# A change to a kernel

A Trainium2 kernel in raw Bass. Each change is traced through the code before it is run; then its result is given, and at the end why.

## The inputs

From the reference program:

~~~python
D_MODEL = 1024
BATCH = 1
SEQ = 512
DEPTH = 1
DEC_BATCH = 1
DEC_SEQ = 1024
PAST_LEN = 128
A_WIDTH = D_MODEL
A_GROUPS = 8
A_GROUP_CH = A_WIDTH // A_GROUPS
CHUNK = 128
HEAD_DIM = 128
N_Q_HEADS = D_MODEL // HEAD_DIM
N_KV_HEADS = 2
WINDOW = 128
BLOCK = 128
ROPE_THETA = 10000.0
Q_W = N_Q_HEADS * HEAD_DIM
KV_W = N_KV_HEADS * HEAD_DIM
IN_W = 2 * A_WIDTH + Q_W + 2 * KV_W + 2 * D_MODEL
SPLITS = (A_WIDTH, 2 * A_WIDTH, 2 * A_WIDTH + Q_W, 2 * A_WIDTH + Q_W + KV_W,
          2 * A_WIDTH + Q_W + 2 * KV_W, 2 * A_WIDTH + Q_W + 2 * KV_W + D_MODEL)
N_GROUPS = 4
EXPERTS_PER_GROUP = 8
N_EXPERTS = N_GROUPS * EXPERTS_PER_GROUP
TOP_K = 2
D_EXPERT = 512
MOE_BLOCK = 128
EPS = 1e-6
NEG = -1e30
kernel_name = "hybrid_sgmlp_swa_hmoe_encoder"
_drawn_inputs = setup_inputs
def setup_inputs(seed: int = 0) -> dict:
    key = jax.random.key(seed)
    ks = jax.random.split(key, 24)
    f32 = jnp.float32
    L = DEPTH
    def nrm(k, shape, scale):
        return jax.random.normal(k, shape, f32) * scale
    def gain(k, shape):
        return 1.0 + 0.01 * jax.random.normal(k, shape, f32)
    return {
        "x_prompt": nrm(ks[0], (BATCH, SEQ, D_MODEL), 1.0),
        "x_sample": nrm(ks[1], (DEC_BATCH, DEC_SEQ, D_MODEL), 1.0),
        "norm_mix_g": gain(ks[2], (L, D_MODEL)),
        "w_in": nrm(ks[3], (L, D_MODEL, IN_W), D_MODEL ** -0.5),
        "norm_v_g": gain(ks[4], (L, A_WIDTH)),
        "w_spatial": nrm(ks[5], (L, A_GROUPS, CHUNK, CHUNK), CHUNK ** -0.5),
        "b_spatial": 1.0 + nrm(ks[6], (L, A_GROUPS, CHUNK), 0.02),
        "q_norm_g": gain(ks[7], (L, HEAD_DIM)),
        "k_norm_g": gain(ks[8], (L, HEAD_DIM)),
        "sink": nrm(ks[9], (L, N_Q_HEADS), 0.5),
        "w_proj_a": nrm(ks[10], (L, A_WIDTH, D_MODEL), A_WIDTH ** -0.5),
        "w_proj_b": nrm(ks[11], (L, Q_W, D_MODEL), Q_W ** -0.5),
        "w_out": nrm(ks[12], (L, D_MODEL, D_MODEL), D_MODEL ** -0.5),
        "norm_ffn_g": gain(ks[13], (L, D_MODEL)),
        "w_router_group": nrm(ks[14], (L, D_MODEL, N_GROUPS), D_MODEL ** -0.5),
        "b_router_group": nrm(ks[15], (L, N_GROUPS), 0.01),
        "w_router_expert": nrm(ks[16], (L, D_MODEL, N_EXPERTS), D_MODEL ** -0.5),
        "b_router_expert": nrm(ks[17], (L, N_EXPERTS), 0.01),
        "w_gate_e": nrm(ks[18], (L, N_EXPERTS, D_MODEL, D_EXPERT), D_MODEL ** -0.5),
        "w_up_e": nrm(ks[19], (L, N_EXPERTS, D_MODEL, D_EXPERT), D_MODEL ** -0.5),
        "w_down_e": nrm(ks[20], (L, N_EXPERTS, D_EXPERT, D_MODEL), D_EXPERT ** -0.5),
    }
def setup_inputs(seed=0):
    import zlib
    import numpy as np
    out = dict(_drawn_inputs(seed))
    spreads = {}
    factors = {'norm_mix_g': 2.896,
     'norm_v_g': 4.546,
     'b_spatial': 3.83,
     'q_norm_g': 8.0,
     'k_norm_g': 8.0,
     'sink': 8.0,
     'norm_ffn_g': 2.959,
     'b_router_group': 26.302,
     'b_router_expert': 3.642}
    for name, (base, spread) in spreads.items():
        noise = np.random.default_rng([zlib.crc32(name.encode()), seed]).standard_normal(out[name].shape)
        drawn = base * np.exp(spread * noise) if base else spread * noise
        out[name] = __import__('jax').numpy.asarray(drawn.astype(out[name].dtype))
    for name, factor in factors.items():
        out[name] = (out[name] * factor).astype(out[name].dtype)
    return out
~~~

## The kernel

This version passes the check below. Parts that the changes do not touch are left out, as marked.

~~~python
from contextlib import ExitStack
import numpy as np
import concourse.bass as bass
from concourse import mybir
F32 = mybir.dt.float32
F32R = mybir.dt.float32r
I32 = mybir.dt.int32
ALU = mybir.AluOpType
ACT = mybir.ActivationFunctionType
AX_X = mybir.AxisListType.X
P = 128
D = 1024
KT = D // P
HD = 128
NH, NKV = 8, 2
REP = NH // NKV
S_PROMPT, S_SAMPLE = 512, 1024
T = S_PROMPT + S_SAMPLE
G = 512
NG = T // G
GT = G // P
NT = T // P
# ... lines 23 to 31 stand in the diff
U0, V0, Q0, K0, VA0, GA0, GB0 = 0, 1024, 2048, 3072, 3328, 3584, 4608
PANELS = [("w_in", K0, 256), ("w_in", VA0, 256), ("w_in", Q0, 512), ("w_in", Q0 + 512, 512),
          ("w_in", GB0, 512), ("w_in", GB0 + 512, 512), ("w_proj_b", 0, 512), ("w_proj_b", 512, 512),
          ("w_in", V0, 512), ("w_in", V0 + 512, 512), ("w_in", U0, 512), ("w_in", U0 + 512, 512),
          ("w_in", GA0, 512), ("w_in", GA0 + 512, 512), ("w_proj_a", 0, 512), ("w_proj_a", 512, 512),
# ... lines 37 to 41 left out
NRAW = 3
NU = NH * GT
SCALE = float(HD) ** -0.5
def mixers(nc, a):
    with ExitStack() as ctx:
        base = nc.sbuf_base + (-nc.sbuf_base) % 64
        arena = {"at": base}
        def place(name, shape, dt, at=None):
# ... lines 50 to 88 left out
        junk, _ = place("junk", [P, D], F32, T2)
# ... lines 90 to 92 left out
        ident, _ = place("ident", [P, P], F32)
# ... lines 94 to 100 left out
        half, _ = place("half", [P, 8], F32)
# ... lines 102 to 110 left out
        aux = [ctx.enter_context(nc.psum_tensor(f"aux{i}", [P, 512], F32)) for i in range(4)]
        def sem(name):
            return ctx.enter_context(nc.semaphore(name))
        raw_in = [sem(f"raw_in{i}") for i in range(NRAW)]
        w_hi_done, w_split, out_ready = sem("w_hi_done"), sem("w_split"), sem("out_ready")
        const_in, const_set, ws_in, ws_ps, ws_done = sem("const_in"), sem("const_set"), sem("ws_in"), sem("ws_ps"), sem("ws_done")
        x_in, xh_in, table_in, bsp_in, x2_in = sem("x_in"), sem("xh_in"), sem("table_in"), sem("bsp_in"), sem("x2_in")
# ... lines 118 to 131 left out
        x2_done, y_out = sem("x2_done"), sem("y_out")
        pool_step, dve_step, settled = sem("pool_step"), sem("dve_step"), sem("settled")
        def quarter(i):
            p, q = divmod(i % QPG, NQ)
            name, c, n = PANELS[p]
            src = a[name][256 * q:256 * q + 256, c:c + n].rearrange("(k p) c -> p k c", p=P)
            buf = raw[i % NRAW][:, 0:2 * n].rearrange("p (k c) -> p k c", k=2)
            return src, buf, w_hi[p % 2][:, 2 * q:2 * q + 2, 0:n], w_lo[p % 2][:, 2 * q:2 * q + 2, 0:n]
        with nc.Block() as block:
            @block.sync
            def _(sp):
                sp.dma_start(ident, a["ident"]).then_inc(const_in, 16)
                sp.dma_start(g_mix, a["norm_mix_g"]).then_inc(const_in, 16)
                for i in range(NRAW):
                    src, buf, _, _ = quarter(i)
# ... lines 147 to 150 left out
                with sp.Fori(0, NG) as g:
                    for i in range(QPG):
                        sp.wait_ge(w_split, g * QPG + (i + 1))
                        src, buf, _, _ = quarter(i + NRAW)
                        sp.dma_start(buf, src).then_inc(raw_in[(i + NRAW) % NRAW], 16)
                sp.wait_ge(w_split, NG * QPG + 1)
                src, buf, _, _ = quarter(NRAW)
                sp.dma_start(buf, src).then_inc(raw_in[0], 16)
            @block.tensor
            def _(pe):
# ... lines 161 to 173 left out
                def transpose_h(g, k, ahead):
                    bank = take(k % 4, g, hT_done, KT, ahead * KT + k + 1)
                    for t in range(GT):
                        mm = pe.transpose(bank[:, t * P:(t + 1) * P], xn[:, t, k * P:(k + 1) * P], ident)
                    mm.then_inc(hT_ps, 1)
                def transpose_halo(g, ahead):
                    for b in range(2):
                        bank = take(b, g, hx_done, 2, 2 * ahead + b + 1)
                        for k in range(4):
                            c = (4 * b + k) * P
                            mm = pe.transpose(bank[:, k * P:(k + 1) * P], xh[:, c:c + P], ident)
# ... lines 185 to 615 left out
            def _(pool):
# ... lines 617 to 625 left out
                    def link():
                        counted["n"] += 1
                        return g * PER_BODY + (base + counted["n"])
# ... lines 629 to 644 left out
                with pool.Fori(0, NG) as g:
# ... lines 646 to 695 left out
                    for c in range(KT):
# ... lines 697 to 699 left out
                        if c >= 4:
                            pool.wait_ge(tanh_a, g * KT + (c - 3))
                            settle()
                            pool.tensor_scalar(sga[:, c - 4, :], sga[:, c - 4, :], 0.5, 0.5, ALU.mult, ALU.add).then_inc(sga_ready, 1)
                    for c in range(4, KT):
                        pool.wait_ge(tanh_a, g * KT + (c + 1))
                        settle()
                        pool.tensor_scalar(sga[:, c, :], sga[:, c, :], 0.5, 0.5, ALU.mult, ALU.add).then_inc(sga_ready, 1)
                    for c in range(KT):
                        pool.wait_ge(ya_gated, g * KT + (c + 1))
                        pool.tensor_tensor(tmp[c % 2], tmp[c % 2], sgb[:, c, :], ALU.add).then_inc(m_ready, 1)
# ... lines 711 to 713 left out
                    pool.dma_start(x2, a["x_all"][bass.ds(g * G, G), :].rearrange("(t p) d -> p t d", p=P)).then_inc(x2_in, 16)
                    load_group(g + 1, g * G + G, g * G + 2 * G)
                    pool.wait_ge(ssx_ready, g * 5 + 10)
                    rms(rsx[:, 0:5], ssx[:, 0:5], 5, D, link).then_inc(rsx_ready, 1)
                    for t in range(GT):
                        pool.wait_ge(x2_done, g * 8 + (8 + 4 + t + 1))
                        settle()
                        for dst in (a["y"], a["x2s"]):
# ... lines 722 to 747 stand in the diff
        prod = sb("r_prod", [P, NT, NE])
        esel, s8 = sb("r_esel", [P, NT, EPG]), sb("r_s8", [P, NT, EPG])
        oh = [sb(f"r_oh{k}", [P, NT, EPG]) for k in range(2)]
        m = [sb(f"r_m{k}", [P, NT]) for k in range(2)]
        dif, ratio, den = sb("r_dif", [P, NT]), sb("r_ratio", [P, NT]), sb("r_den", [P, NT])
        A = [sb(f"r_A{k}", [P, NT, NE]) for k in range(2)]
# ... lines 754 to 843 stand in the diff
                act.activation(ratio, dif, ACT.Exp).then_inc(ratio_done, 1)
            @block.vector
            def _(dve):
                n = [0]
                def link(ins):
                    n[0] += 1
                    ins.then_inc(step, 1)
                    dve.wait_ge(step, n[0])
                def over(ap, n_):
                    return ap.unsqueeze(2).to_broadcast([P, NT, n_])
                def across(ap):
                    return ap.unsqueeze(1).to_broadcast([P, NT, ap.shape[-1]])
                dve.memset(zero, 0.0).then_inc(zero_set, 1)
                dve.memset(onesr, 1.0)
# ... lines 858 to 870 stand in the diff
                    link(dve.tensor_reduce(top, vals, AX_X, ALU.max))
                    link(dve.tensor_tensor(scratch, vals, over(top, width), ALU.is_equal))
                    link(dve.scalar_tensor_tensor(out=scratch, in0=scratch, scalar=-100.0, in1=across(cst[:, 0, 0:width]),
                                                  op0=ALU.mult, op1=ALU.add))
# ... lines 875 to 877 left out
                dve.tensor_tensor(s4, gl, over(gmax, N_GROUPS), ALU.subtract).then_inc(gsub_ready, 1)
# ... lines 879 to 885 left out
                dve.tensor_tensor(dif, m[1], m[0], ALU.subtract).then_inc(dif_ready, 1)
# ... lines 887 to 891 left out
                dve.sem_inc(A_ready, 1)
                dve.wait_ge(eg_done, 1)
                link(dve.reduce_sum(gsum, eg, AX_X))
                link(dve.reciprocal(gp, gsum))
# ... lines 896 to 964 stand in the diff
        xT = sb("e_xT", [P, KT, P])
        th, hid, hidT = sb("e_th", [P, DE]), sb("e_hid", [P, DE]), sb("e_hidT", [P, DE // P, P])
        yo = sb("e_yo", [P, D])
# ... lines 968 to 976 stand in the diff
        ss_done, rs_done, shifted, pstep, settled = (
            sem("e_ss_done"), sem("e_rs_done"), sem("e_shifted"), sem("e_pstep"), sem("e_settled"))
# ... lines 979 to 1015 stand in the diff
                pe.wait_ge(const_in, 32)
                def turn_x(i):
                    pe.wait_ge(x_in, (i + 1) * 16)
                    for b in range(2):
                        for k in range(4):
                            c = (4 * b + k) * P
                            mm = pe.transpose(ps_x[b][:, k * P:(k + 1) * P], xg[:, c:c + P], ident)
                        mm.then_inc(x_ps, 1)
                def gate_up(i):
                    pe.wait_ge(xT_done, i * 2 + 2)
                    for w, ps, w_in, done in ((wg, ps_g, wg_in, g_ps), (wu, ps_u, wu_in, u_ps)):
                        for k in range(KT):
                            if k % 4 == 0:
                                pe.wait_ge(w_in[k // 4], (i + 1) * 16)
                            mm = pe.matmul(ps[:], xT[:, k, :], w[:, k, :], start=(k == 0), stop=(k == KT - 1))
                            if k % 4 == 3:
                                mm.then_inc(done, 1)
                def down(i):
                    pe.wait_ge(hidT_done, i + 1)
                    for k in range(DE // P):
                        if k % 2 == 0:
                            pe.wait_ge(wd_in[k // 2], (i + 1) * 16)
                        for h in range(2):
                            mm = pe.matmul(ps_y[h][:], hidT[:, k, :], wd[:, k, h * 512:(h + 1) * 512], start=(k == 0),
# ... lines 1040 to 1042 left out
                def turn_hidden(i):
                    pe.wait_ge(hid_done, i + 1)
                    for k in range(DE // P):
                        mm = pe.transpose(ps_h[:, k * P:(k + 1) * P], hid[:, k * P:(k + 1) * P], ident)
# ... lines 1047 to 1085 left out
            def _(dve):
# ... lines 1087 to 1095 left out
                def glu(i):
# ... lines 1097 to 1099 left out
                    dve.wait_ge(u_ps, i * 2 + 2)
                    dve.scalar_tensor_tensor(out=hid, in0=th, scalar=hrs2, in1=ps_u[:], op0=ALU.mult, op1=ALU.mult).then_inc(hid_done, 1)
                def weigh(i):
                    dve.wait_ge(y_ps, i * 2 + 6)
                    dve.wait_ge(shifted, i + 1)
                    for h in range(2):
                        dve.tensor_scalar(yo[:, h * 512:(h + 1) * 512], ps_y[h][:], prv[:, 1:2], None, ALU.mult).then_inc(yo_done, 1)
# ... lines 1107 to 1112 left out
                    weigh(i - 1)
                weigh(n - 1)
            @block.gpsimd
            def _(pool):
# ... lines 1117 to 1131 stand in the diff
                    pool.indirect_dma_start(xg, None, a["x2s"], bass.IndirectOffsetOnAxis(ap=nxt[:, 0:1].bitcast(I32), axis=0)).then_inc(x_in, 16)
                def root(i, link):
                    pool.wait_ge(ss_done, i + 1)
                    pool.sem_inc(settled, 1)
                    pool.tensor_scalar(ms, ss, 1.0 / D, EPS, ALU.mult, ALU.add).then_inc(pstep, 1)
                    pool.wait_ge(pstep, link(1))
                    pool.tensor_tensor(rs, ms, half, ALU.pow).then_inc(pstep, 1)
                    pool.wait_ge(pstep, link(2))
                    pool.sem_inc(settled, 1)
                    pool.tensor_scalar(hrs, rs, 0.5, 1.0, ALU.mult, ALU.mult).then_inc(pstep, 1)
                    pool.wait_ge(pstep, link(3))
                    pool.tensor_tensor(hrs2, hrs, rs, ALU.mult).then_inc(rs_done, 1)
# ... lines 1144 to 1171 stand in the diff
                    pool.wait_ge(yo_done, i * 2 + 2)
                    pool.sem_inc(settled, 1)
# ... lines 1174 to 1180 stand in the diff
                scatter()
                pool.wait_ge(y_out, n * 16 + 16)
_WEIGHTS = ["norm_mix_g", "w_in", "norm_v_g", "w_spatial", "b_spatial", "q_norm_g", "k_norm_g", "sink", "w_proj_a",
            "w_proj_b", "w_out", "norm_ffn_g", "w_router_group", "b_router_group", "w_router_expert",
            "b_router_expert", "w_gate_e", "w_up_e", "w_down_e"]
def tables():
    half = HD // 2
# ... lines 1188 to 1192 left out
    for g in range(NG + 1):
        start = max(g - 1, 0) * G
        length = S_PROMPT if g == 0 else S_SAMPLE
        for t in range(5):
            ang = (start + t * P + np.arange(P)).astype(np.float32)[:, None] * inv[None, :]
            rope[g, :, t, 0], rope[g, :, t, 1] = np.cos(ang), np.sin(ang)
# ... lines 1199 to 1209 stand in the diff
    import concourse.bacc as bacc
    from concourse.bass_utils import run_bass_kernel_spmd
    xp, xs = np.asarray(x_prompt)[0], np.asarray(x_sample)[0]
    w = {name: np.asarray(weights[name])[0] for name in _WEIGHTS}
# ... lines 1214 to 1221 left out
    nc = bacc.Bacc("TRN2", target_bir_lowering=False, num_devices=1, dynamic_dma_scratch_size=4096)
    a = {}
    for name in arrays:
        arrays[name] = np.ascontiguousarray(arrays[name])
# ... lines 1226 to 1237 stand in the diff
~~~

## The check

Each version is built for the chip and then run in the instruction-level simulator with its race detector on. The run must end, and the outputs must be finite and agree with the reference within bounds. A version can fail by a data race, a semaphore race, a deadlock, NaN or inf, wrong values, a read of memory that it has not written, or a refusal by the build. The simulator fills memory that was never written with NaN and refuses most reads of bytes that still belong to an earlier tile. The race detector takes semaphore waits and drains, with what follows from them, as order. Queue order serves between TensorE's matmuls and transposes, except in the row-tile case below; on another engine it does not order a compute instruction's write after an earlier compute instruction's read, whatever the distance. It also counts as data races, when nothing orders them, two engines on one PSUM bank and 32-partition quadrant, reads included; two matmuls from different row tiles of one tiling mode into one bank and quadrant; and two Pool instructions in which different Q7 cores both read or both write the same 16 partitions, the cores being counted from each operand's start partition. A wait on an engine's compute instruction covers its earlier compute instructions. Most reads of SBUF or PSUM bytes last written under another tensor's name are refused, padding included.

## Change 1, to the kernel above

~~~diff
--- before.py
+++ after.py
@@ -23,9 +23,9 @@
 N_GROUPS, EPG = 4, 8
 NE = N_GROUPS * EPG
 DE = 512
-CAP = T
 MAXB = 2 * T // P + NE
 NTAB = MAXB + 8
+TW = 3
 EPS = 1e-6
 NEG = -1e30
 BIG = 3e38
@@ -722,26 +722,28 @@
                             pool.dma_start(dst[bass.ds(g * G + t * P, P), :], x2[:, t, :]).then_inc(y_out, 16)
                     pool.wait_ge(y_out, g * 2 * GT * 16 + 2 * GT * 16)
                 assert counted["n"] == PER_BODY, counted
-def route(nc, a):
+def route(nc, a, held):
     with ExitStack() as ctx:
         def sb(name, shape, dt=F32):
             return ctx.enter_context(nc.sbuf_tensor(name, shape, dt))[...]
         def sem(name):
             return ctx.enter_context(nc.semaphore(name))
+        NR = N_GROUPS + NE
+        NX = NT // 2
         x = sb("r_x", [P, NT, D])
         junk = sb("r_junk", [P, D])
-        h2T = sb("r_h2T", [P, 2, KT, G])
-        w_r = sb("r_w", [P, KT, N_GROUPS + NE])
-        bias = sb("r_bias", [P, N_GROUPS + NE])
+        xT = sb("r_xT", [P, 4, KT, P])
+        w_r = sb("r_w", [P, KT, NR])
+        bias = sb("r_bias", [P, NR])
         g_ffn = sb("r_g", [P, KT])
         ident, upper, ones = sb("r_ident", [P, P]), sb("r_upper", [P, P]), sb("r_ones", [P, P])
-        cst = sb("r_cst", [P, 2, EPG + NE])
-        ids = sb("r_ids", [P, NT], I32)
-        pad = sb("r_pad", [P, CAP * NE // P, 2])
+        cst = sb("r_cst", [P, 2, EPG])
+        row = sb("r_row", [P, P])
+        ids, pad_id = sb("r_ids", [P, NT]), sb("r_pad_id", [P, 1])
         zero = sb("r_zero", [P, D])
-        half = sb("r_half", [P, NT])
+        half = sb("r_half", [P, GT])
         ss, rs = sb("r_ss", [P, NT]), sb("r_rs", [P, NT])
-        logits = sb("r_logits", [P, NT, N_GROUPS + NE])
+        logits = sb("r_logits", [P, NT, NR])
         gmax, gsum, gp = sb("r_gmax", [P, NT]), sb("r_gsum", [P, NT]), sb("r_gp", [P, NT])
         s4, eg, ohg = sb("r_s4", [P, NT, N_GROUPS]), sb("r_eg", [P, NT, N_GROUPS]), sb("r_ohg", [P, NT, N_GROUPS])
         pick = sb("r_pick", [P, NT])
@@ -754,90 +756,112 @@
         Asum = sb("r_Asum", [P, NT, NE])
         cum = sb("r_cum", [P, NT + 1, NE])
         pos = sb("r_pos", [P, NT, NE])
+        gate, value = sb("r_gate", [P, 2, NT]), sb("r_value", [P, 2, NT])
         dest_f, dest = sb("r_dest_f", [P, 2, NT]), sb("r_dest", [P, 2, NT], I32)
-        ent = sb("r_ent", [P, 2, NT, 2])
-        nb_i, nb = sb("r_nb_i", [1, NE], I32), sb("r_nb", [1, NE])
-        pend = sb("r_pend", [1, NE])
-        onesr = sb("r_onesr", [1, NE])
-        bi = sb("r_bi", [1, NTAB])
-        cmp_, cmpe = sb("r_cmp", [1, NTAB, NE]), sb("r_cmpe", [1, NTAB, NE])
-        be, bs, bb = sb("r_be", [1, NTAB]), sb("r_bs", [1, NTAB]), sb("r_bb", [1, NTAB])
-        new = sb("r_new", [1, NTAB])
-        tab = sb("r_tab", [1, 4, NTAB], I32)
+        part_i, blk_i = sb("r_part_i", [P, 2, NT], I32), sb("r_blk_i", [P, 2, NT], I32)
+        part, blk = sb("r_part", [P, 2, NT]), sb("r_blk", [P, 2, NT])
+        in_part = sb("r_in_part", [P, 2 * NT, P])
+        in_blk = sb("r_in_blk", [P, 2 * NT, NTAB])
+        carried = sb("r_carried", [P, 2 * NT, 2, NTAB])
+        nb_i, nb = sb("r_nb_i", [P, NE], I32), sb("r_nb", [P, NE])
+        pend, first = sb("r_pend", [P, NE]), sb("r_first", [P, NE])
+        onesr = sb("r_onesr", [P, NE])
+        before, starts = sb("r_before", [P, NE]), sb("r_starts", [P, NE])
+        be, bs = sb("r_be", [P, 1]), sb("r_bs", [P, 1])
+        tabT = sb("r_tabT", [P, TW], I32)
         bank = [ctx.enter_context(nc.psum_tensor(f"r_ps{i}", [P, 512], F32)) for i in range(8)]
-        const_in, x_in, zero_set, set_done, ids_done, pads_out, slots_set = (
-            sem("r_const_in"), [sem(f"r_x_in{i}") for i in range(NG)], sem("r_zero_set"), sem("r_set_done"),
-            sem("r_ids_done"), sem("r_pads_out"), sem("r_slots_set"))
-        sq_done, rs_done, t_ps, t_done, l_ps, l_done = (
-            sem("r_sq_done"), sem("r_rs_done"), sem("r_t_ps"), sem("r_t_done"), sem("r_l_ps"), sem("r_l_done"))
+        ident_in, const_in, x_in, zero_set, set_done, wr_done, pads_out = (
+            sem("r_ident_in"), sem("r_const_in"), [sem(f"r_x_in{i}") for i in range(NX)], sem("r_zero_set"),
+            sem("r_set_done"), sem("r_wr_done"), sem("r_pads_out"))
+        sq_done, rs_done, x_ps, xT_act, xT_dve, l_ps = (
+            sem("r_sq_done"), sem("r_rs_done"), sem("r_x_ps"), sem("r_xT_act"), sem("r_xT_dve"), sem("r_l_ps"))
         gsub_ready, eg_done, dif_ready, ratio_done, A_ready, rank_ps = (
             sem("r_gsub_ready"), sem("r_eg_done"), sem("r_dif_ready"), sem("r_ratio_done"), sem("r_A_ready"), sem("r_rank_ps"))
-        step, pstep, ent_ready, tab_ready, list_out, tab_out = (
-            sem("r_step"), sem("r_pstep"), sem("r_ent_ready"), sem("r_tab_ready"), sem("r_list_out"), sem("r_tab_out"))
+        step, pstep, half_ready, carried_ready, part_ready, slots_ps, tab_ready, tab_out = (
+            sem("r_step"), sem("r_pstep"), sem("r_half_ready"), sem("r_carried_ready"), sem("r_part_ready"),
+            sem("r_slots_ps"), sem("r_tab_ready"), sem("r_tab_out"))
         with nc.Block() as block:
             @block.sync
             def _(sp):
-                for dst, name in ((ident, "ident"), (g_ffn, "norm_ffn_g"), (upper, "upper")):
-                    sp.dma_start(dst, a[name]).then_inc(const_in, 16)
+                def load_x(i):
+                    sp.dma_start(x[:, 2 * i:2 * i + 2, :],
+                                 a["x2s"][2 * i * P:(2 * i + 2) * P, :].rearrange("(t p) d -> p t d", p=P)).then_inc(x_in[i], 16)
+                sp.dma_start(ident, a["ident"]).then_inc(ident_in, 16)
+                load_x(0)
+                sp.dma_start(g_ffn, a["norm_ffn_g"]).then_inc(const_in, 16)
                 sp.dma_start(w_r[:, :, 0:N_GROUPS], a["w_router_group"].rearrange("(k p) c -> p k c", p=P)).then_inc(const_in, 16)
                 sp.dma_start(w_r[:, :, N_GROUPS:], a["w_router_expert"].rearrange("(k p) c -> p k c", p=P)).then_inc(const_in, 16)
+                load_x(1)
                 sp.dma_start(bias[:, 0:N_GROUPS], a["b_router_group"].to_broadcast([P, N_GROUPS])).then_inc(const_in, 16)
                 sp.dma_start(bias[:, N_GROUPS:], a["b_router_expert"].to_broadcast([P, NE])).then_inc(const_in, 16)
-                sp.dma_start(cst, a["counts"].to_broadcast([P, 2 * (EPG + NE)]).rearrange("p (a b) -> p a b", a=2)).then_inc(const_in, 16)
-                sp.dma_start(bi, a["blocks"]).then_inc(const_in, 16)
-                for r in range(NG):
-                    sp.dma_start(x[:, r * GT:(r + 1) * GT, :],
-                                 a["x2s"][r * G:(r + 1) * G, :].rearrange("(t p) d -> p t d", p=P)).then_inc(x_in[r], 16)
+                for i in range(2, NX):
+                    load_x(i)
+                sp.dma_start(upper, a["upper"]).then_inc(const_in, 16)
+                sp.dma_start(cst, a["counts"].to_broadcast([P, 2 * EPG]).rearrange("p (a b) -> p a b", a=2)).then_inc(const_in, 16)
+                sp.dma_start(row, a["row"].to_broadcast([P, P])).then_inc(const_in, 16)
+                sp.dma_start(ids, a["ids"]).then_inc(const_in, 16)
                 sp.wait_ge(zero_set, 1)
                 for dst in (a["y"], a["x2s"]):
                     sp.dma_start(dst[T:T + P, :], zero).then_inc(pads_out, 16)
                 sp.wait_ge(tab_ready, 1)
-                sp.dma_start(a["table"], tab).then_inc(tab_out, 16)
+                sp.dma_start(a["table"].rearrange("o (n c) -> (o n) c", c=TW), tabT[0:NTAB, :]).then_inc(tab_out, 16)
                 sp.wait_ge(tab_out, 16)
+                sp.dma_start(held["tab"], a["table"]).then_inc(held["tab_in"], 16)
+                sp.wait_ge(held["tab_in"], 16)
+                e = sp.value_load(held["tab"][0:1, 0:1], min_val=0, max_val=NE - 1)
+                for w in ("g", "u", "d"):
+                    load_weights(sp, a, held, w, e, None, None)
                 sp.wait_ge(pads_out, 32)
             @block.tensor
             def _(pe):
-                pe.wait_ge(const_in, 9 * 16)
-                def transposes(r, k):
-                    pe.wait_ge(x_in[r], 16)
-                    n = r * KT + k
-                    if n >= 4:
-                        pe.wait_ge(t_done, n - 3)
-                    for t in range(GT):
-                        mm = pe.transpose(bank[n % 4][:, t * P:(t + 1) * P], x[:, r * GT + t, k * P:(k + 1) * P], ident)
-                    mm.then_inc(t_ps, 1)
-                def products(r):
-                    pe.wait_ge(t_done, (r + 1) * KT)
-                    for t in range(GT):
-                        for k in range(KT):
-                            mm = pe.matmul(bank[4 + r][:, 64 * t:64 * t + N_GROUPS + NE], h2T[:, r % 2, k, t * P:(t + 1) * P],
-                                           w_r[:, k, :], start=(k == 0), stop=(k == KT - 1))
+                def turn(t):
+                    pe.wait_ge(x_in[t // 2], 16)
+                    for b in range(2):
+                        if t >= 2:
+                            pe.wait_ge((xT_act, xT_dve)[b], t - 1)
+                        ps = bank[2 * (t % 2) + b]
+                        for k in range(4):
+                            c = (4 * b + k) * P
+                            mm = pe.transpose(ps[:, k * P:(k + 1) * P], x[:, t, c:c + P], ident)
+                        mm.then_inc(x_ps, 1)
+                def product(t):
+                    for k in range(KT):
+                        if k % 4 == 0:
+                            pe.wait_ge((xT_act, xT_dve)[k // 4], t + 1)
+                        c = 64 * (t % GT)
+                        mm = pe.matmul(bank[4 + t // GT][:, c:c + NR], xT[:, t % 4, k, :], w_r[:, k, :],
+                                       start=(k == 0), stop=(k == KT - 1))
                     mm.then_inc(l_ps, 1)
-                for r in range(NG):
-                    for k in range(KT):
-                        transposes(r, k)
-                    products(r)
+                pe.wait_ge(ident_in, 16)
+                turn(0)
+                pe.wait_ge(wr_done, 1)
+                for t in range(NT):
+                    if t + 1 < NT:
+                        turn(t + 1)
+                    product(t)
                 pe.wait_ge(A_ready, 1)
                 pe.wait_ge(set_done, 1)
+                pe.wait_ge(const_in, 9 * 16)
                 flat = Asum.rearrange("p t e -> p (t e)")
-                pe.matmul(bank[0][:, 0:NT * NE], upper, flat, start=True, stop=True)
                 pe.matmul(bank[1][:, 0:NT * NE], ones, flat, start=True, stop=True).then_inc(rank_ps, 1)
+                pe.matmul(bank[0][:, 0:NT * NE], upper, flat, start=True, stop=True).then_inc(rank_ps, 1)
+                pe.wait_ge(carried_ready, 2)
+                for i in range(2 * NT):
+                    pe.wait_ge(part_ready, i + 1)
+                    mm = pe.matmul(bank[2][:, 0:2 * NTAB], in_part[:, i, :], carried[:, i, :, :].rearrange("p c b -> p (c b)"),
+                                   start=(i == 0), stop=(i == 2 * NT - 1))
+                mm.then_inc(slots_ps, 1)
             @block.scalar
             def _(act):
-                act.wait_ge(const_in, 9 * 16)
-                for r in range(NG):
-                    act.wait_ge(x_in[r], 16)
-                    for k in range(KT):
-                        n = r * KT + k
-                        act.wait_ge(t_ps, n + 1)
-                        if r == 2 and k == 0:
-                            act.wait_ge(l_ps, 1)
-                        act.activation(h2T[:, r % 2, k, :], bank[n % 4][:], ACT.Copy, scale=g_ffn[:, k:k + 1]).then_inc(t_done, 1)
-                        if k % 2:
-                            t = r * GT + k // 2
-                            if t:
-                                act.wait_ge(sq_done, t)
-                            act.activation(junk, x[:, t, :], ACT.Square, accum_out=ss[:, t:t + 1]).then_inc(sq_done, 1)
+                for t in range(NT):
+                    act.wait_ge(x_ps, 2 * t + 1)
+                    if t >= 4:
+                        act.wait_ge(l_ps, t - 3)
+                    act.activation(xT[:, t % 4, 0:4, :], bank[2 * (t % 2)][:].rearrange("p (k q) -> p k q", k=4),
+                                   ACT.Copy).then_inc(xT_act, 1)
+                    if t:
+                        act.wait_ge(sq_done, t)
+                    act.activation(junk, x[:, t, :], ACT.Square, accum_out=ss[:, t:t + 1]).then_inc(sq_done, 1)
                 act.wait_ge(gsub_ready, 1)
                 act.activation(eg, s4, ACT.Exp).then_inc(eg_done, 1)
                 act.wait_ge(dif_ready, 1)
@@ -858,13 +882,22 @@
                 dve.memset(cum[:, 0, :], 0.0)
                 dve.memset(ones, 1.0).then_inc(set_done, 1)
                 dve.wait_ge(set_done, 1)
-                dve.wait_ge(const_in, 9 * 16)
-                dve.wait_ge(rs_done, 1)
+                for t in range(NT):
+                    if t == 1:
+                        dve.wait_ge(const_in, 9 * 16)
+                        dve.tensor_tensor(w_r, w_r, g_ffn.unsqueeze(2).to_broadcast([P, KT, NR]), ALU.mult).then_inc(wr_done, 1)
+                    dve.wait_ge(x_ps, 2 * t + 2)
+                    if t >= 4:
+                        dve.wait_ge(l_ps, t - 3)
+                    dve.tensor_copy(xT[:, t % 4, 4:8, :], bank[2 * (t % 2) + 1][:].rearrange("p (k q) -> p k q", k=4)).then_inc(xT_dve, 1)
+                link(dve.tensor_scalar(pad_id, ids[:, 0:1], float(T), None, ALU.add))
                 for r in range(NG):
-                    dve.wait_ge(l_ps, r + 1)
-                    for t in range(GT):
-                        ins = dve.scalar_tensor_tensor(out=logits[:, r * GT + t, :], in0=bank[4 + r][:, 64 * t:64 * t + N_GROUPS + NE],
-                                                       scalar=rs[:, r * GT + t:r * GT + t + 1], in1=bias, op0=ALU.mult, op1=ALU.add)
+                    dve.wait_ge(rs_done, r + 1)
+                    dve.wait_ge(l_ps, (r + 1) * GT)
+                    for i in range(GT):
+                        t = r * GT + i
+                        ins = dve.scalar_tensor_tensor(out=logits[:, t, :], in0=bank[4 + r][:, 64 * i:64 * i + NR],
+                                                       scalar=rs[:, t:t + 1], in1=bias, op0=ALU.mult, op1=ALU.add)
                 link(ins)
                 gl, el = logits[:, :, 0:N_GROUPS], logits[:, :, N_GROUPS:]
                 def first_max(vals, width, top, scratch, onehot):
@@ -896,69 +929,75 @@
                 dve.wait_ge(ratio_done, 1)
                 link(dve.tensor_scalar(den, ratio, 1.0, None, ALU.add))
                 link(dve.reciprocal(den, den))
-                link(dve.tensor_tensor(ent[:, 0, :, 1], gp, den, ALU.mult))
-                dve.wait_ge(ids_done, 1)
-                for k in range(2):
-                    dve.tensor_copy(ent[:, k, :, 0].bitcast(I32), ids)
-                link(dve.tensor_tensor(ent[:, 1, :, 1], ent[:, 0, :, 1], ratio, ALU.mult))
+                link(dve.tensor_tensor(gate[:, 0, :], gp, den, ALU.mult))
+                link(dve.tensor_tensor(gate[:, 1, :], gate[:, 0, :], ratio, ALU.mult))
                 dve.wait_ge(rank_ps, 1)
                 for t in range(NT):
                     link(dve.tensor_tensor(cum[:, t + 1, :], bank[1][:, t * NE:(t + 1) * NE], cum[:, t, :], ALU.add))
+                link(dve.tensor_scalar(nb_i, cum[:, NT, :], float(P - 1), None, ALU.add))
+                link(dve.tensor_scalar(nb_i, nb_i, 7, None, ALU.arith_shift_right))
+                link(dve.tensor_copy(nb, nb_i))
+                link(dve.tensor_tensor_scan(pend, onesr, nb, 0.0, ALU.mult, ALU.add))
+                link(dve.tensor_scalar(before, pend, ids[:, 0:1], None, ALU.is_le))
+                link(dve.reduce_sum(be, before, AX_X))
+                link(dve.tensor_tensor(starts, before, pend, ALU.mult))
+                link(dve.tensor_reduce(bs, starts, AX_X, ALU.max))
+                dve.tensor_scalar(tabT[:, 0:1], be, float(NE - 1), None, ALU.min)
+                dve.tensor_tensor(tabT[:, 1:2], bs, ids[:, 0:1], ALU.is_equal)
+                link(dve.tensor_copy(tabT[:, 2:3], pend[:, NE - 1:NE]))
+                dve.sem_inc(tab_ready, 1)
+                link(dve.tensor_tensor(first, pend, nb, ALU.subtract))
+                dve.wait_ge(rank_ps, 2)
                 link(dve.tensor_tensor(pos, bank[0][:, 0:NT * NE].rearrange("p (t e) -> p t e", t=NT), cum[:, 0:NT, :], ALU.add))
-                link(dve.tensor_tensor(pos, pos, across(cst[:, 0, EPG:]), ALU.add))
+                link(dve.scalar_tensor_tensor(out=pos, in0=across(first), scalar=float(P), in1=pos, op0=ALU.mult, op1=ALU.add))
                 for k in range(2):
                     link(dve.tensor_tensor(prod, A[k], pos, ALU.mult))
                     link(dve.reduce_sum(dest_f[:, k, :], prod, AX_X))
-                dve.tensor_copy(dest, dest_f).then_inc(ent_ready, 1)
-                link(dve.tensor_scalar(nb_i, cum[0:1, NT, :], float(P - 1), None, ALU.add))
-                link(dve.tensor_scalar(nb_i, nb_i, 7, None, ALU.arith_shift_right))
-                link(dve.tensor_copy(nb, nb_i))
-                link(dve.tensor_tensor_scan(pend, onesr, nb, 0.0, ALU.mult, ALU.add))
-                link(dve.tensor_tensor(cmp_, pend.unsqueeze(1).to_broadcast([1, NTAB, NE]),
-                                       bi.unsqueeze(2).to_broadcast([1, NTAB, NE]), ALU.is_le))
-                link(dve.reduce_sum(be, cmp_, AX_X))
-                link(dve.tensor_tensor(cmpe, cmp_, pend.unsqueeze(1).to_broadcast([1, NTAB, NE]), ALU.mult))
-                link(dve.tensor_reduce(bs, cmpe, AX_X, ALU.max))
-                link(dve.tensor_scalar(be, be, float(NE - 1), None, ALU.min))
-                link(dve.tensor_tensor(bb, bi, bs, ALU.subtract))
-                link(dve.tensor_tensor(new, bi, bs, ALU.is_equal))
-                link(dve.tensor_scalar(bb, bb, float(P), None, ALU.mult))
-                link(dve.scalar_tensor_tensor(out=bb, in0=be, scalar=float(CAP), in1=bb, op0=ALU.mult, op1=ALU.add))
-                link(dve.tensor_scalar(bb, bb, float(NE * CAP - P), None, ALU.min))
-                dve.tensor_copy(tab[:, 0, :], be)
-                dve.tensor_copy(tab[:, 1, :], bb)
-                dve.tensor_copy(tab[:, 3, :], new)
-                link(dve.tensor_copy(tab[:, 2, :], pend[:, NE - 1:NE].to_broadcast([1, NTAB])))
-                dve.sem_inc(tab_ready, 1)
+                link(dve.tensor_copy(dest, dest_f))
+                dve.tensor_scalar(part_i, dest, P - 1, None, ALU.bitwise_and)
+                link(dve.tensor_scalar(blk_i, dest, 7, None, ALU.arith_shift_right))
+                dve.tensor_copy(blk, blk_i)
+                link(dve.tensor_copy(part, part_i))
+                link(dve.tensor_tensor(value, ids.unsqueeze(1).to_broadcast([P, 2, NT]), part, ALU.subtract))
+                link(dve.tensor_scalar(value, value, float(-T), None, ALU.add))
+                link(dve.tensor_tensor(in_blk, blk.rearrange("p k t -> p (k t)").unsqueeze(2).to_broadcast([P, 2 * NT, NTAB]),
+                                       row[:, 0:NTAB].unsqueeze(1).to_broadcast([P, 2 * NT, NTAB]), ALU.is_equal))
+                for c, what in ((0, value), (1, gate)):
+                    dve.tensor_tensor(carried[:, :, c, :], in_blk,
+                                      what.rearrange("p k t -> p (k t)").unsqueeze(2).to_broadcast([P, 2 * NT, NTAB]),
+                                      ALU.mult).then_inc(carried_ready, 1)
+                for i in range(2 * NT):
+                    dve.tensor_scalar(in_part[:, i, :], row, part.rearrange("p k t -> p (k t)")[:, i:i + 1], None,
+                                      ALU.is_equal).then_inc(part_ready, 1)
+                dve.wait_ge(slots_ps, 1)
+                dve.tensor_scalar(held["slots"][:, :, 0].bitcast(I32), bank[2][:, 0:NTAB], pad_id, None, ALU.add)
+                dve.tensor_copy(held["slots"][:, :, 1], bank[2][:, NTAB:2 * NTAB])
             @block.gpsimd
             def _(pool):
-                pool.memset(half, -0.5)
-                pool.iota(pad[:, :, 0].bitcast(I32), pattern=[[0, CAP * NE // P // P], [1, P]], base=T, channel_multiplier=0)
-                pool.memset(pad[:, :, 1], 0.0)
-                pool.iota(ids, pattern=[[P, NT]], base=0, channel_multiplier=1).then_inc(ids_done, 1)
-                pool.wait_ge(ids_done, 1)
-                pool.dma_start(a["slots"].rearrange("(p c) two -> p c two", p=P), pad).then_inc(slots_set, 16)
-                pool.wait_ge(sq_done, NT)
-                pool.tensor_scalar(rs, ss, 1.0 / D, EPS, ALU.mult, ALU.add).then_inc(pstep, 1)
-                pool.wait_ge(pstep, 1)
-                pool.tensor_tensor(rs, rs, half, ALU.pow).then_inc(rs_done, 1)
-                pool.wait_ge(ent_ready, 1)
-                pool.wait_ge(slots_set, 16)
-                for k in range(2):
-                    for t in range(NT):
-                        pool.indirect_dma_start(a["slots"], bass.IndirectOffsetOnAxis(ap=dest[:, k, t:t + 1], axis=0),
-                                                ent[:, k, t, :], None).then_inc(list_out, 16)
-                pool.wait_ge(list_out, 2 * NT * 16)
-def experts(nc, a):
+                pool.memset(half, -0.5).then_inc(half_ready, 1)
+                pool.wait_ge(half_ready, 1)
+                for r in range(NG):
+                    pool.wait_ge(sq_done, (r + 1) * GT)
+                    tiles = slice(r * GT, (r + 1) * GT)
+                    pool.tensor_scalar(rs[:, tiles], ss[:, tiles], 1.0 / D, EPS, ALU.mult, ALU.add).then_inc(pstep, 1)
+                    pool.wait_ge(pstep, r + 1)
+                    pool.tensor_tensor(rs[:, tiles], rs[:, tiles], half, ALU.pow).then_inc(rs_done, 1)
+def load_weights(sp, a, held, w, e, new, free):
+    dst, name = held["w" + w], {"g": "w_gate_e", "u": "w_up_e", "d": "w_down_e"}[w]
+    k = dst.shape[1] // 2
+    for h in range(2):
+        if free is not None:
+            free(h)
+        src = a[name][bass.ds(e, 1), h * k * P:(h + 1) * k * P, :].rearrange("o (k p) c -> p (o k) c", p=P)
+        sp.dma_start(dst[:, h * k:(h + 1) * k, :], src, cond=new, bounds_check=None).then_inc(held[f"w{w}_in"][h], 16)
+def experts(nc, a, held):
     with ExitStack() as ctx:
         def sb(name, shape, dt=F32):
             return ctx.enter_context(nc.sbuf_tensor(name, shape, dt))[...]
         def sem(name):
             return ctx.enter_context(nc.semaphore(name))
-        wg, wu, wd = sb("e_wg", [P, KT, DE]), sb("e_wu", [P, KT, DE]), sb("e_wd", [P, DE // P, D])
-        tab = sb("e_tab", [1, 4, NTAB], I32)
+        wg, wu, wd, tab, slots = (held[name] for name in ("wg", "wu", "wd", "tab", "slots"))
         ident, g_ffn, half = sb("e_ident", [P, P]), sb("e_g", [P, KT]), sb("e_half", [P, 1])
-        ring = sb("e_ring", [P, 4, 2])
         nxt, prv = sb("e_nxt", [P, 2]), sb("e_prv", [P, 2])
         xg, junk = sb("e_xg", [P, D]), sb("e_junk", [P, D])
         ss, ms, rs, hrs, hrs2 = (sb(f"e_{n}", [P, 1]) for n in ("ss", "ms", "rs", "hrs", "hrs2"))
@@ -968,9 +1007,8 @@
         ps_g, ps_u, ps_h = (ctx.enter_context(nc.psum_tensor(f"e_ps{n}", [P, 512], F32)) for n in "guh")
         ps_x = [ctx.enter_context(nc.psum_tensor(f"e_psx{i}", [P, 512], F32)) for i in range(2)]
         ps_y = [ctx.enter_context(nc.psum_tensor(f"e_psy{i}", [P, 512], F32)) for i in range(2)]
-        tab_in, const_in, set_done = sem("e_tab_in"), sem("e_const_in"), sem("e_set_done")
-        wg_in, wu_in, wd_in = ([sem(f"e_{n}_in{h}") for h in range(2)] for n in ("wg", "wu", "wd"))
-        slots_in, x_in, y_out = sem("e_slots_in"), sem("e_x_in"), sem("e_y_out")
+        tab_in, wg_in, wu_in, wd_in = (held[name] for name in ("tab_in", "wg_in", "wu_in", "wd_in"))
+        const_in, set_done, x_in, y_out = sem("e_const_in"), sem("e_set_done"), sem("e_x_in"), sem("e_y_out")
         g_ps, u_ps, x_ps, y_ps, h_ps = sem("e_g_ps"), sem("e_u_ps"), sem("e_x_ps"), sem("e_y_ps"), sem("e_h_ps")
         xT_done, tanh_done, glu_done, hid_done, hidT_done, yo_done = (
             sem("e_xT_done"), sem("e_tanh_done"), sem("e_glu_done"), sem("e_hid_done"), sem("e_hidT_done"), sem("e_yo_done"))
@@ -979,37 +1017,30 @@
         with nc.Block() as block:
             def blocks(eng):
                 eng.wait_ge(tab_in, 16)
-                return eng.value_load(tab[0:1, 2, 0:1], min_val=2 * T // P, max_val=MAXB)
+                return eng.value_load(tab[0:1, 2:3], min_val=2 * T // P, max_val=MAXB)
             @block.sync
             def _(sp):
-                reads = {"w_gate_e": g_ps, "w_up_e": u_ps, "w_down_e": y_ps}
-                sp.dma_start(tab, a["table"]).then_inc(tab_in, 16)
+                reads = {"g": g_ps, "u": u_ps, "d": y_ps}
                 sp.dma_start(ident, a["ident"]).then_inc(const_in, 16)
                 sp.dma_start(g_ffn, a["norm_ffn_g"]).then_inc(const_in, 16)
                 n = blocks(sp)
-                def load(i, dst, name, w_in):
-                    e = sp.value_load(tab[0:1, 0, bass.ds(i, 1)], min_val=0, max_val=NE - 1)
-                    new = sp.value_load(tab[0:1, 3, bass.ds(i, 1)], min_val=0, max_val=1)
-                    k = dst.shape[1] // 2
-                    for h in range(2):
-                        if not isinstance(i, int):
-                            sp.wait_ge(reads[name], i * 2 + (h + (3 if name == "w_down_e" else -1)))
+                def load(i, w):
+                    e = sp.value_load(tab[0:1, bass.ds(i * TW, 1)], min_val=0, max_val=NE - 1)
+                    new = sp.value_load(tab[0:1, bass.ds(i * TW + 1, 1)], min_val=0, max_val=1)
+                    def free(h):
+                        if isinstance(i, int):
+                            sp.wait_ge(reads[w], i * 2 + h - 1)
+                        else:
+                            sp.wait_ge(reads[w], i * 2 + (h + (3 if w == "d" else -1)))
                             sp.sem_inc(settled, 1)
-                        elif i:
-                            sp.wait_ge(reads[name], i * 2 + h - 1)
-                        src = a[name][bass.ds(e, 1), h * k * P:(h + 1) * k * P, :].rearrange("o (k p) c -> p (o k) c", p=P)
-                        sp.dma_start(dst[:, h * k:(h + 1) * k, :], src, cond=None if isinstance(i, int) and not i else new,
-                                     bounds_check=None).then_inc(w_in[h], 16)
-                load(0, wg, "w_gate_e", wg_in)
-                load(0, wu, "w_up_e", wu_in)
-                load(0, wd, "w_down_e", wd_in)
-                load(1, wg, "w_gate_e", wg_in)
-                load(1, wu, "w_up_e", wu_in)
+                    load_weights(sp, a, held, w, e, new, free)
+                load(1, "g")
+                load(1, "u")
                 with sp.Fori(1, n - 1) as i:
-                    load(i + 1, wg, "w_gate_e", wg_in)
-                    load(i + 1, wu, "w_up_e", wu_in)
-                    load(i, wd, "w_down_e", wd_in)
-                load(n - 1, wd, "w_down_e", wd_in)
+                    load(i + 1, "g")
+                    load(i + 1, "u")
+                    load(i, "d")
+                load(n - 1, "d")
             @block.tensor
             def _(pe):
                 n = blocks(pe)
@@ -1117,15 +1148,9 @@
                 pool.memset(half, -0.5).then_inc(set_done, 1)
                 n = blocks(pool)
                 pool.wait_ge(set_done, 1)
-                def load_slots(i):
-                    first = pool.value_load(tab[0:1, 1, bass.ds(i, 1)], min_val=0, max_val=NE * CAP - P)
-                    pool.dma_start(ring[:, i % 4, :] if isinstance(i, int) else ring[:, bass.ds(i % 4, 1), :],
-                                   a["slots"][bass.ds(first, P), :]).then_inc(slots_in, 16)
                 def entry(i):
-                    return ring[:, i % 4, :] if isinstance(i, int) else ring[:, bass.ds(i % 4, 1), :].rearrange("p o c -> p (o c)")
+                    return slots[:, i, :] if isinstance(i, int) else slots[:, bass.ds(i, 1), :].rearrange("p o c -> p (o c)")
                 def gather(i, copied):
-                    pool.wait_ge(slots_in, i * 16 + 16)
-                    pool.sem_inc(settled, 1)
                     pool.tensor_copy(nxt, entry(i)).then_inc(pstep, 1)
                     pool.wait_ge(pstep, copied)
                     pool.sem_inc(settled, 1)
@@ -1144,28 +1169,25 @@
                 def scatter():
                     pool.indirect_dma_start(a["y"], bass.IndirectOffsetOnAxis(ap=prv[:, 0:1].bitcast(I32), axis=0), yo, None,
                                             compute_op=ALU.add).then_inc(y_out, 16)
-                load_slots(0)
-                pool.iota(prv[:, 0:1].bitcast(I32), pattern=[[0, 1]], base=T, channel_multiplier=1)
+                gather(0, 1)
+                pool.tensor_copy(prv, entry(NTAB - 1))
                 pool.memset(yo, 0.0).then_inc(pstep, 1)
-                pool.wait_ge(pstep, 1)
+                pool.wait_ge(pstep, 2)
                 scatter()
-                gather(0, 2)
-                load_slots(1)
                 root(0, lambda k: 2 + k)
                 pool.wait_ge(x_ps, 2)
                 pool.wait_ge(x_in, 16)
                 gather(1, 6)
-                load_slots(2)
                 pool.wait_ge(hid_done, 1)
                 root(1, lambda k: 6 + k)
                 with pool.Fori(1, n) as i:
                     pool.wait_ge(x_ps, i * 2 + 2)
                     pool.wait_ge(x_in, i * 16 + 16)
+                    pool.sem_inc(settled, 1)
                     gather(i + 1, i * 4 + 6)
-                    load_slots(i + 2)
                     pool.wait_ge(y_out, i * 16)
                     pool.sem_inc(settled, 1)
-                    pool.tensor_copy(prv, entry(i + 3)).then_inc(shifted, 1)
+                    pool.tensor_copy(prv, entry(i - 1)).then_inc(shifted, 1)
                     pool.wait_ge(hid_done, i + 1)
                     root(i + 1, lambda k: i * 4 + (6 + k))
                     pool.wait_ge(shifted, i)
@@ -1174,7 +1196,7 @@
                     scatter()
                 pool.wait_ge(y_out, n * 16)
                 pool.sem_inc(settled, 1)
-                pool.tensor_copy(prv, entry(n + 3)).then_inc(shifted, 1)
+                pool.tensor_copy(prv, entry(n - 1)).then_inc(shifted, 1)
                 pool.wait_ge(shifted, n)
                 pool.wait_ge(yo_done, n * 2 + 2)
                 pool.sem_inc(settled, 1)
@@ -1199,11 +1221,9 @@
         for m, block in enumerate((0, 1, GT - 1)):
             pos = start + block * P + k
             mask[g, :, m] = np.where(band & (pos >= 0) & (pos < length), 0.0, NEG)
-    counts = np.zeros((2, EPG + NE), np.float32)
-    counts[0, :EPG] = np.arange(EPG)
-    counts[1, :EPG] = np.arange(EPG) - 100
-    counts[0, EPG:] = np.arange(NE) * CAP
-    return {"counts": counts.reshape(1, -1), "blocks": np.arange(NTAB, dtype=np.float32)[None, :],
+    counts = np.stack([np.arange(EPG), np.arange(EPG) - 100]).astype(np.float32)
+    return {"counts": counts.reshape(1, -1), "row": np.arange(P, dtype=np.float32)[None, :],
+            "ids": np.ascontiguousarray(np.arange(T, dtype=np.float32).reshape(NT, P).T),
             "upper": np.triu(np.ones((P, P), np.float32), 1), "ident": np.eye(P, dtype=np.float32), "rope": rope.reshape((NG + 1) * P, -1),
             "mask": mask.reshape((NG + 1) * P, -1)}
 def kernel(x_prompt, x_sample, **weights):
@@ -1226,12 +1246,19 @@
         a[name] = nc.dram_tensor(name, arrays[name].shape, mybir.dt.from_np(arrays[name].dtype), kind="ExternalInput").ap()
     a["y"] = nc.dram_tensor("y", (T + P, D), F32, kind="ExternalOutput").ap()
     a["x2s"] = nc.dram_tensor("x2s", (T + P, D), F32, kind="Internal").ap()
-    a["slots"] = nc.dram_tensor("slots", (NE * CAP, 2), F32, kind="Internal").ap()
-    a["table"] = nc.dram_tensor("table", (1, 4, NTAB), I32, kind="Internal").ap()
+    a["table"] = nc.dram_tensor("table", (1, NTAB * TW), I32, kind="Internal").ap()
     build(nc, a)
     y = run_bass_kernel_spmd(nc, [arrays], core_ids=[0]).results[0]["y"]
     return y[None, :S_PROMPT], y[None, S_PROMPT:T]
 def build(nc, a):
     mixers(nc, a)
-    route(nc, a)
-    experts(nc, a)
+    with ExitStack() as ctx:
+        held = {}
+        for name, shape, dt in (("wg", [P, KT, DE], F32), ("wu", [P, KT, DE], F32), ("wd", [P, DE // P, D], F32),
+                                ("slots", [P, NTAB, 2], F32), ("tab", [1, NTAB * TW], I32)):
+            held[name] = ctx.enter_context(nc.sbuf_tensor(name, shape, dt))[...]
+        held["tab_in"] = ctx.enter_context(nc.semaphore("tab_in"))
+        for w in ("wg", "wu", "wd"):
+            held[w + "_in"] = [ctx.enter_context(nc.semaphore(f"{w}_in{h}")) for h in range(2)]
+        route(nc, a, held)
+        experts(nc, a, held)
~~~

### Trace

1. Hunks in order.
 - Constants: `CAP` goes, `TW = 3` comes.
 - `route` buffers: `h2T` becomes `xT` [P,4,KT,P]; `row`, `pad_id`, `gate`, `value`, `part`, `blk`, `in_part`, `in_blk`, `carried` and `tabT` are new.
 - `route` semaphores: `ident_in`, six `x_in`, `wr_done`, `xT_act`, `xT_dve`, `carried_ready`, `part_ready`, `slots_ps`.
 - SP: new load order, table through DRAM into `held["tab"]`, first weights issued in `route`.
 - PE: banks 0-3 for turns, 4-6 for logits, then 1, 0 and 2.
 - ACT and DVE split the evacuation; `g_ffn` is folded into `w_r`.
 - DVE tail: table by partition, slots by matmul on bank 2.
 - Pool in `route`: `rs` in three parts.
 - `experts`: held buffers, flat table, slots read from SBUF instead of `ring`.
 - Host: `row`, `ids`, smaller `counts`, `table` (1,192). `build` owns `held`.

2. Does `const_in` reach 144? The increments are g_ffn, two for w_r, two for bias, upper, cst, row and ids: nine. `ident` has its own semaphore. SP waits on nothing before these, so `const_in` reaches 9*16.

3. Startup cycle? PE does `turn(0)` (x_ps 2) and waits `wr_done`. DVE copies tile 0 on x_ps 2, waits const_in 144, multiplies `w_r` and increments `wr_done`. Neither needs the other's later work. `w_r` is read by PE only after this, and `g_ffn.unsqueeze(2).to_broadcast([P, KT, NR])` has shape [128,8,36], matching `w_r`. The factor g moves from x to w, which is the same product.

4. Turn banks. Tile 0 uses 0,1; tile 1 uses 2,3; tile 2 waits both counters at 1, i.e. tile 0 evacuated; tile 11 waits 10, i.e. tile 9. ACT takes bank 2*(t%2) at x_ps 2t+1, DVE takes the odd one at 2t+2. Each bank has one reader, ordered with PE.

5. xT slots. Tile 4 writes slot 0 after l_ps 1 (product 0); tile 11 writes slot 3 after l_ps 8 (product 7). PE order is turn 1, product 0, turn 2, product 1, and so on. Turn 5 needs tile 3 evacuated, which needs no product. Tile 4's evacuation needs product 0, already issued. No cycle appears.

6. Logits share a bank at columns 0, 64, 128, 192, and each `start` clears the bits of the whole bank. The groups run one after another, so a finished group loses only bits, not data, as the Trainium skill's PSUM page states. DVE reads bank 4+r after l_ps 4(r+1), when PE has moved to another bank. This sharing is harmless.

7. `rs`. Pool waits sq_done 4, 8, 12, uses `half` [P,4] on four columns, waits pstep r+1 between write and pow. DVE waits rs_done r+1. `junk` is guarded by `sq_done` t. ACT's read of x follows x_ps, which follows PE's `x_in` wait.

8. Rank products: bank 1 increments first, bank 0 second. DVE reads bank 1 at rank_ps 1 while PE writes bank 0; it reads bank 0 at 2. Bank 0's last tile (10) was evacuated before product 10. Different banks, so no conflict.

9. Table. `cum[:, NT, :]` is equal on all partitions because `ones` sums them. `pend <= p` gives on partition p the expert of block p; the max of `before*pend` is its start. Block 0 gives bs 0 and new 1. Beyond the end, be is capped at 31. The link after the third column covers the two earlier unlinked writes, then `tab_ready` rises. [64,3] goes to DRAM contiguously, SP waits tab_out 16, reloads [1,192], waits `tab_in`, then value_loads. Column 2 of block 0 is the total.

10. Destinations. `first = pend - nb`; pos = 128*first + rank + cum. The largest block index is 55, below NTAB 64. `bitwise_and` 127 and shift 7 work on int32 `dest`, and the link on `blk_i` covers `part_i`. Casts to fp32 follow, linked.

11. Slot matmul. in_part is [token, part], carried flat is [token, 128], so the output is bank 2 [part, 2*64]. Index i runs (k t) in both. Value is ids - part - 1536; adding pad_id = p + 1536 with p = part restores ids. Empty slots give 1536+p and gate 0. Take token 0 at part 5: -1541 + 1541 = 0. Each slot has one contributor, integers are small and the other factor is 1 or 0. PE waits carried_ready 2 and part_ready 1..24; DVE waits slots_ps 1. Bank 2's last tile was 11 (odd), evacuated before product 11.

12. Operand legality: the DVE writes of `slots` take one PSUM input, an SBUF [P,1] fp32 scalar, and write int32 or fp32 at stride 2 in SBUF. All 64 blocks of both columns are written, so no byte of `slots` is left unwritten.

13. Are the last two DVE writes ordered with Pool's `gather(0, 1)` in `experts`? They carry no increment. They stand at the end of one `nc.Block()`, the reader in the next. Whether a block's exit drains engines is not printed. The kernel's style waits explicitly for most DMAs before a block's end and otherwise reuses the same memory and PSUM across blocks, which fits an engine drain and barrier there. This remains the main doubt.

14. Weight DMAs issued in `route` are not awaited there. Their targets and semaphores live in `held` outside both blocks. PE waits w_in 16 before reading block 0. SP's `load(1, "g")` waits g_ps 1 and 2, after PE consumed each half. For "d", block 1 is loaded inside the loop at y_ps i*2+h+3, unchanged.

15. Pool in `experts`. pstep: gather(0) 1, memset 2, root(0) 3-5, gather(1) 6, root(1) 7-9, i=1: gather(2) 10 and root 11-13. These match `copied` and `link`. The wait at 2 covers the `prv` copy. entry(63) is always padding, so the first scatter adds zeros to rows 1536+. `nxt` is overwritten only after x_in has covered the earlier gather. `prv` becomes entry(i-1), what the old (i+3)%4 held; the last is entry(n-1). Its overwrite waits y_out i*16. The highest index read dynamically is n <= 56.

16. Removed waits: slots_in, list_out, slots_set, ent_ready and ids_done vanish with their increments; no printed wait still names them.

17. Space: held 50,432 bytes, x 49,152, xT 16,384, in_part, in_blk and carried 30,720, junk and zero 8,192, the rest under 25 KB. About 175 KB lies far below the limit.

18. Weighing: no fault is found in counts, banks, values or shapes. The riskiest new access is Pool's read of `slots` across the block boundary, closed by the boundary between the two `with nc.Block() as block:` sections if it drains; a data race would be the failure otherwise. The forecast is a pass.

Verdict before the run: it passes the check (chance of passing: 80 in 100).

### Result

The version passed the check.

## Why change 1 passed

A near version failed with a data race:

~~~text
PsumBankConflict: PSUM bank conflict (core 0): DVE READ(r_ps6) and the earlier PE WRITE(r_ps6) both use PSUM bank 6, partitions 0-31, and nothing orders them: the earlier instruction is PE instruction #6581 and engine DVE is only synchronized with PE instructions through #6566.
Prior Instruction I-6495 :  PE Matmult out=[dt.float32@r_ps6_set+192:[[512, 128], [1, 36]]] in=[dt.float32@r_w_set+216:[[288, 128], [1, 36]], dt.float32@r_xT_set+3840:[[4096, 128], [1, 128]]] start_tensor_calc=False stop_tensor_calc=False tile_size=(128, 128) tile_position=(0, 0) 
[cut]
~~~

From that version to this one:

~~~diff
--- before.py
+++ after.py
@@ -894,7 +894,7 @@
                 for r in range(NG):
                     dve.wait_ge(rs_done, r + 1)
+                    dve.wait_ge(l_ps, (r + 1) * GT)
                     for i in range(GT):
                         t = r * GT + i
-                        dve.wait_ge(l_ps, t + 1)
                         ins = dve.scalar_tensor_tensor(out=logits[:, t, :], in0=bank[4 + r][:, 64 * i:64 * i + NR],
                                                        scalar=rs[:, t:t + 1], in1=bias, op0=ALU.mult, op1=ALU.add)
~~~

The easiest place to break is the logits banks. `product(t)` puts four tiles into one bank, `bank[4 + t // GT][:, c:c + NR]` at columns 0, 64, 128 and 192, and DVE reads those columns while PE may still be filling the rest. Disjoint columns do not help: the check and the Trainium skill's PSUM page both count two engines on one bank and quadrant as a conflict.

The line that keeps it right is `dve.wait_ge(l_ps, (r + 1) * GT)`, before the reads of group r. At 4, 8 and 12 all four products of bank 4, 5 or 6 are complete, and PE never writes that bank again in `route`.

The near version waited only `l_ps, t + 1`. Its message names bank 6 and a matmul at column offset 192, which is 64 * 3, so tile 11. The `w_r` offset 216 is 6 * 36 and the xT offset 3840 is 3 * 1024 + 6 * 128, so k = 6 in slot 3. DVE was synchronised only through PE instruction #6566, while the write was #6581. The DVE tile is not printed; likely it is tile 8, the first read of bank 6, made after `l_ps` reached 9, since #6566 lies before product 10. The wait for 12 orders that read after the write.

The trace in hindsight. The forecast was right. Step 6 decided it: it names the shared bank and the wait at 4(r+1), "when PE has moved to another bank", though its stress lay more on the cleared bits than on the collision that the near version shows. Step 10's largest block index of 55 is the loose bound from `MAXB`, since 3,072 entries over 32 experts fill at most 55 blocks, so index 54, still below 64. Step 13 rested on unprinted behaviour at the end of a block; the pass settles that doubt for this checker, and the chip was not run. Step 14's treatment of "d" rested partly on left-out increments of `y_ps`; the pass settles that too, for this checker only. The recounts of 144 on `const_in`, `pstep` up to 13 and 50,432 held bytes agree with the code.

To carry over. When several matmul groups share one PSUM bank and quadrant at different columns and another engine evacuates them, check that its first read waits for the last group written to that bank, not just for the group it reads, or that PE waits for each such read before it writes that bank again.
